# A change to a kernel

A Trainium2 kernel in raw Bass. Each change is traced through the code before it is run; then its result is given, and at the end why.

## The inputs

From the reference program:

~~~python
D_MODEL = 1024
BATCH = 1
SEQ = 512
DEPTH = 2
DEC_BATCH = 1
DEC_SEQ = 32
PAST_LEN = 1024
CHUNK = 64
KEY_BLOCK = 16
N_AB = (DEPTH + 1) // 2
N_C = DEPTH // 2
D_A = D_MODEL
P_A = 64
H_A = D_A // P_A
N_A = 128
G_A = 2
CONV_K = 4
CONV_DIM_A = D_A + 2 * G_A * N_A
H_B = 4
DK_B = D_MODEL // 2 // H_B
DV_B = D_MODEL // H_B
GLA_LOWRANK = 16
GLA_GATE_NORM = 16.0
HGRN_EXPAND = 128
H_C = D_MODEL // HGRN_EXPAND
DK_C = HGRN_EXPAND
DV_C = D_MODEL // H_C
D_C = H_C * DK_C
D_FF = 2816
EPS = 1e-6
TINY = 1e-30
IN_AB = D_A + CONV_DIM_A + H_A + 2 * H_B * DK_B + 2 * H_B * DV_B + GLA_LOWRANK
IN_C = 2 * D_C + 2 * H_C * DV_C
F32 = jnp.float32
kernel_name = 'hybrid_ssd_gla_hgrn2_macaron_stream'
~~~

The reference program's inputs, by name, type and shape:

~~~text
x_prompt: float32 [1, 512, 1024]
x_sample: float32 [1, 32, 1024]
state_ssm: float32 [1, 1, 16, 64, 128]
state_conv: float32 [1, 1, 3, 1536]
state_gla: float32 [1, 1, 4, 128, 256]
state_hgrn: float32 [1, 1, 8, 128, 128]
norm_ffn1: float32 [2, 1024]
ffn1_w_gu: float32 [2, 1024, 5632]
ffn1_w_down: float32 [2, 2816, 1024]
norm_mix: float32 [2, 1024]
ab_w_in: float32 [1, 1024, 5664]
ssm_conv_w: float32 [1, 4, 1536]
ssm_conv_b: float32 [1, 1536]
ssm_dt_bias: float32 [1, 16]
ssm_a_log: float32 [1, 16]
ssm_d: float32 [1, 16]
ssm_norm_w: float32 [1, 1024]
gla_w_gk: float32 [1, 16, 512]
gla_b_gk: float32 [1, 512]
gla_norm_w: float32 [1, 256]
ab_w_out: float32 [1, 2048, 1024]
c_w_in: float32 [1, 1024, 4096]
hgrn_lb_logits: float32 [1, 1024]
hgrn_norm_w: float32 [1, 128]
c_w_out: float32 [1, 1024, 1024]
norm_ffn2: float32 [2, 1024]
ffn2_w_gu: float32 [2, 1024, 5632]
ffn2_w_down: float32 [2, 2816, 1024]
norm_final: float32 [1024]
~~~

## The kernel

This version passes the check below. Parts that the changes do not touch are left out, as marked.

~~~python
from contextlib import ExitStack
import concourse.bass as bass
from concourse import mybir
F = mybir.dt.float32
FR = mybir.dt.float32r
I32 = mybir.dt.int32
ALU = mybir.AluOpType
ACT = mybir.ActivationFunctionType
ds = bass.ds
P = 128
D = 1024
KT = D // P
TP, TS = 512, 32
T = TP + TS
HT = T // 2
CH = 128
NC = TP // CH
# ... lines 18 to 30 left out
V_GN, V_HN, V_BG, V_LB = 128, 130, 131, 135
NV = 143
NORM_COL = [V_F1, V_MIX, V_F2, V_F1 + 8, V_MIX + 8, V_F2 + 8, V_FIN]
CONV = [8, 9, 10, 11] + list(range(KT))
OPEN = 5
ORDER = list(range(OPEN, KT)) + list(range(OPEN))
def dense_plan():
    phases, rows = [], []
# ... lines 39 to 62 left out
def build(nc, a, o):
    phases, unit_rows = dense_plan()
    plan = {name: (u, n, k) for name, u, n, k in phases}
    with ExitStack() as ctx:
        def sem(name):
            return ctx.enter_context(nc.semaphore(name))
        def at(name, shape, offset, dt=F):
            return nc.alloc_sbuf_tensor_at(name, [P] + list(shape), dt, offset=offset)
# ... lines 71 to 81 left out
        raw_at = [w[0] + s * 12 * P * 4 for s in range(4)]
        raw = [place(f"raw{s}", [12, P], w) for s in range(4)]
        whi_at = [w[0] + s * 12 * P * 4 for s in range(2)]
# ... lines 85 to 91 left out
        ACC = place("ACC", [T], w)
        assert 2 * T >= D
        ident = place("ident", [P], w)
        ones = place("ones", [P], w)
# ... lines 96 to 98 left out
        eps = place("eps", [1], w)
# ... lines 100 to 104 left out
        rows = place("rows", [3, P], w)
# ... lines 106 to 117 left out
        yout = place("yout", [NC + 1, D], w)
        YRS = place("YRS", [NC + 1], w)
        w = [free]
        DTG = place("DTG", [T], w)
        WGK = place("WGK", [512], w)
        keep_ab = w[0]
# ... lines 124 to 130 stand in the diff
        BC = place("BC", [4, T], w)
        XX = place("XX", [2, T], w)
        SZ = place("SZ", [2, T], w)
        XE = [place(f"XE{b}", [T + 6], w) for b in range(2)]
        CV = [place(f"CV{b}", [T + 3], w) for b in range(2)]
        XLAST = place("XLAST", [P], w)
        h0_at = w[0]
        H0 = place("H0", [KT, P], w)
        HIO = at("HIO", [KT, P], h0_at)
        HSIO = place("HSIO", [KT, P], w)
        LM = place("LM", [2, NC, CH], w)
        LMS = place("LMS", [2, TS], w)
# ... lines 143 to 145 left out
        EP = place("EP", [T], w)
        SS = place("SS", [NC + 1, P], w)
        DTT = place("DTT", [NC + 1, 48], w)
# ... lines 149 to 153 left out
        RY = place("RY", [T], w)
        CLST = place("CLST", [P], w)
        DCOL = place("DCOL", [KT], w)
        D16 = place("D16", [1], w)
# ... lines 158 to 163 stand in the diff
            m = {"xl_at": start}
            for n, s in dict(xl=[LV - 1, T], gw=[T]).items():
                m[n] = place(tag + n, s, w)
            m["qw_at"] = w[0]
            for n, s in dict(qw=[2, T], kw=[2, T], qe=[2, T], bw=[T], e1=[T], vw=[nv, TPAD], kd=[TPAD],
                             vt=[NC + 1, nv * P], kt=[NC + 1, P], att=[NC, CH], ac=[NC + 1, 32], s=[NC + 1, nv * P],
# ... lines 170 to 190 left out
        PD = ctx.enter_context(nc.psum_tensor("PD", [P, 4, 512], F))
        PM = ctx.enter_context(nc.psum_tensor("PM", [P, 4, 512], F))
# ... lines 193 to 196 left out
        def tile(x, m):
            return x[:, ds(m, 1), :].rearrange("p a t -> p (a t)")
        names = """hi_ready lo_ready unit_done pair_read consts_made rows_landed vec_psum vec_ready x_psum h_ready
# ... lines 200 to 206 stand in the diff
            kv_psum s_ready o_psum o_copied o_mean o_rstd o_scaled oh_ready head_out s0_landed sp_stored ss_stored
            g_scaled gs_ready go_made goh_ready gol_ready yt_psum yt_copied rows_late vec_late late_ready ssq_clear rs_col rs_diag rs_psum yf_ready y_col y_rs y_scaled ya_scaled""".split()
        S = {n: sem(n) for n in names}
# ... lines 210 to 229 left out
        def _(sp):
# ... lines 231 to 235 left out
            for col, name, pat, n in [
# ... lines 237 to 239 left out
                sp.dma_start(rows[col % P:col % P + n, col // P, :], a[name].rearrange(pat, p=P)).then_inc(S["rows_late"], 16)
# ... lines 241 to 279 left out
            sp.wait_ge(S["last_copied"], 1)
            sp.dma_start(o["conv_p"].rearrange("o b r (c p) -> (o b r c) p", p=P), CLST[0:36, :]).then_inc(S["last_stored"], 16)
            sp.dma_start(o["conv_s"].rearrange("o b r (c p) -> (o b r c) p", p=P), CLST[36:72, :]).then_inc(S["last_stored"], 16)
            sp.wait_ge(S["hout_copied"], KT)
            for dst, src in ((o["ssm_p"], HIO), (o["ssm_s"], HSIO)):
                for e in range(2):
                    sp.dma_start(dst.rearrange(ssm, e=2)[e * PA:(e + 1) * PA], src[e * PA:(e + 1) * PA, :, :]).then_inc(S["hout_stored"], 16)
# ... lines 287 to 408 left out
        def _(act):
            A = act.activation
            def logs_set():
                act.preload_act_table_set("natural_log_exp_and_others")
# ... lines 413 to 467 left out
            def last_outs(name, e):
# ... lines 469 to 485 left out
                A(yout[:, 3, :], yout[:, 3, :], ACT.Copy, scale=YRS[:, 3:4]).then_inc(S["ya_scaled"], 1)
                act.wait_ge(S["ya_scaled"], 1)
                act.dma_start(o["y_p"][0, 3 * CH:4 * CH, :], yout[:, 3, :]).then_inc(y_stored, 16)
            act.wait_ge(S["consts_made"], 1)
            for col, name, pat, n in [
# ... lines 491 to 494 left out
                act.dma_start(rows[col:col + n, 0, :], a[name].rearrange(pat, p=P)).then_inc(S["rows_landed"], 16)
# ... lines 496 to 499 left out
            def first_x(m):
                act.wait_ge(S["h_ready"], m + 1)
                A(XH[:, m, :], H[:, m, :], ACT.Copy, scale=vec[:, V_F1 + m:V_F1 + m + 1]).then_inc(S["xh_ready"], 1)
            def first_w(u):
                act.wait_ge(raw_landed[u], 16)
                A(whi[u][:, 0:KT, :], raw[u][:, 0:KT, :], ACT.Copy).then_inc(S["hi_ready"], 1)
# ... lines 506 to 529 left out
            A(RCOL[:, :], RCOL[:, :], ACT.Exp, scale=-0.5).then_inc(S["rs_col"], 1)
            act.wait_ge(S["rs_psum"], 1)
            A(RS[:, :], PM[:, 0:2, :].rearrange("p s t -> p (s t)")[:, 0:T], ACT.Copy).then_inc(S["rs_ready"], 1)
# ... lines 533 to 537 left out
            A(LB[:, 1, :], LB[:, 0, :], ACT.Exp).then_inc(S["lb_exp"], 1)
# ... lines 539 to 542 left out
            def weights(u):
                hi(u, 0, unit_rows[u])
            ub, ux, uy = plan["ab_bc"][0], plan["ab_xz"][0], plan["ab_outy0"][0]
# ... lines 546 to 554 left out
            def dt_log():
                act.wait_ge(S["dt_plus"], 1)
                A(DTW[0:HA, 4, :], DTW[0:HA, 3, :], ACT.Ln).then_inc(S["dt_log"], 1)
            def first_tap(k):
                act.wait_ge(S["row_placed"], k + 1)
                act.drain()
                A(CV[k % 2][:, :], XE[k % 2][:, 0:T + 3], ACT.Identity, scale=vec[:, V_CW + CONV[k]:V_CW + CONV[k] + 1],
                  bias=vec[:, V_CB + CONV[k]:V_CB + CONV[k] + 1]).then_inc(S["first_tap"], 1)
            def conv_silu(k):
                dst = BC[:, k, :] if k < 4 else XX[:, k % 2, :]
                act.wait_ge(S["conv_ready"], k + 1)
                A(dst[:, 0:TP], CV[k % 2][:, 0:TP], ACT.Silu)
                A(dst[:, TP:T], CV[k % 2][:, TP + 3:T + 3], ACT.Silu).then_inc(S["xc_ready"], 1)
            def z_silu(m):
                act.wait_ge(S["z_scaled"], m + 1)
                A(SZ[:, m % 2, :], SZ[:, m % 2, :], ACT.Silu).then_inc(S["sz_ready"], 1)
# ... lines 571 to 576 stand in the diff
                act.drain().then_inc(S["h0_ready"], 1)
            def b_rows():
                act.wait_ge(S["b_turned"], 1)
                for g in range(2):
                    A(BT[:, 0:NC, g, :], PM[:, 2 + g, :].rearrange("p (c n) -> p c n", c=NC), ACT.Copy)
                    A(BT[0:TS, NC, g, :], PM[0:TS, 1, (2 + g) * P:(3 + g) * P], ACT.Copy)
                act.drain().then_inc(S["bt_ready"], 1)
            def end_exps():
                act.wait_ge(S["end_diff"], 1)
                A(EE[:, :, :], EE[:, :, :], ACT.Exp)
                A(DE[:, 0:NC, :], DE[:, 0:NC, :], ACT.Exp)
                A(DE[0:TS, NC, :], DE[0:TS, NC, :], ACT.Exp)
                act.drain().then_inc(S["end_exp"], 1)
            def differences(j):
                act.wait_ge(S["cum_psum"], j + 1)
                for e in range(2):
# ... lines 593 to 617 stand in the diff
                act.wait_ge(S["y_weighted"], m + 1)
                A(YH[:, m, :], Y[:, m, :], ACT.Copy).then_inc(S["yh_ready"], 1)
            def gate_silus(m):
# ... lines 621 to 631 stand in the diff
                weights(ub + k + 2)
                first_tap(k)
                if k:
                    silu_set()
                    conv_silu(k - 1)
# ... lines 637 to 681 stand in the diff
            for m in range(4, KT):
                y_high(m)
            run("ab_outy1", lambda i, b: None)
            def heads(name, nh, m, g0, scale, t0):
# ... lines 686 to 691 left out
                def weights(h, b):
                    u = u0 + 4 * h + b
                    hi(u, 0, unit_rows[u])
# ... lines 695 to 700 left out
                def gate_logits(j):
                    absolute = m["kw"][:, j % 2, :]
                    act.wait_ge(S["gk_psum"], j + 1)
                    bias = vec[:, V_BG + j:V_BG + j + 1]
# ... lines 705 to 730 left out
                def decay(j):
                    act.wait_ge(S["b_ready"], j + g0 + 1)
                    A(e1[:, :], bw[:, :], ACT.Exp, scale=scale).then_inc(S["e1_ready"], 1)
                def end_decay(j):
                    for c in range(NC + 1):
                        t0, t1 = c * CH, (c + 1) * CH if c < NC else T
                        end = m["be"][:, c:c + 1] if gla else bw[:, t1 - 1:t1]
                        last = A(kd[:, t0:t1], bw[:, t0:t1], ACT.Exp, scale=-scale, bias=end)
                    last.then_inc(S["kd_exp"], 1)
                def exps(j, lo, up):
                    for n in range(lo, up):
                        act.wait_ge(S["tree_diff"], (LV - 1) * (j + g0) + (n + 1))
                        t = TP if n < 2 else T
                        A(m["xl"][:, n, 0:t], m["xl"][:, n, 0:t], ACT.Exp, scale=scale).then_inc(S["tree_exp"], 1)
# ... lines 745 to 777 left out
                def rstd(j):
# ... lines 779 to 781 left out
                    A(m["rh"][:, :], m["rh"][:, :], ACT.Exp, scale=-0.5).then_inc(S["o_rstd"], 1)
# ... lines 783 to 915 left out
        def _(dve):
            TT, STT, TSC = dve.tensor_tensor, dve.scalar_tensor_tensor, dve.tensor_scalar
# ... lines 918 to 1001 left out
            for m in range(KT):
# ... lines 1003 to 1005 left out
                STT(XL[:, m, :], H[:, m, :], vec[:, V_F1 + m:V_F1 + m + 1], XH[:, m, :].bitcast(F),
                    ALU.mult, ALU.subtract).then_inc(S["xl_ready"], 1)
# ... lines 1008 to 1012 left out
            TT(LB[:, 0, :], vec[:, V_LB:V_LB + KT], vec[:, V_LB:V_LB + KT], ALU.subtract).then_inc(S["lb_in"], 1)
# ... lines 1014 to 1033 left out
            ub, ux, uy = plan["ab_bc"][0], plan["ab_xz"][0], plan["ab_outy0"][0]
# ... lines 1035 to 1044 left out
            def taps(k):
                e, cv = XE[k % 2], CV[k % 2]
                dve.wait_ge(S["first_tap"], k + 1)
                for n in range(1, 4):
                    col = V_CW + CONV[k] + NXT * n
                    last = STT(cv[:, :], e[:, n:n + T + 3], vec[:, col:col + 1], cv[:, :], ALU.mult, ALU.add)
                    if n < 3:
                        dve.drain()
                last.then_inc(S["conv_ready"], 1)
# ... lines 1054 to 1064 left out
            def dt_plus():
                dve.wait_ge(S["dt_exp"], 1)
                TSC(d[3], d[2], 1.0, None, ALU.add).then_inc(S["dt_plus"], 1)
# ... lines 1068 to 1089 left out
            def dt_cumulated():
                TSC(d[5], DC[0:HA, :], DTW[0:HA, 7, 2:3], -1.0, ALU.mult, ALU.mult)
                dve.drain()
                dve.tensor_tensor_scan(d[3], d[6], d[5], 0.0, ALU.mult, ALU.add)
                dve.drain()
                dve.tensor_copy(DC[32:32 + HA, :], d[3])
                dve.drain()
                for c in range(NC + 1):
# ... lines 1098 to 1103 stand in the diff
                dve.tensor_copy(DTT[0:TS, NC, :], PM[0:TS, 0, 256:304])
                dve.tensor_copy(EE[:, :, :], PM[:, 0, 320:320 + (NC + 1) * HA].rearrange("p (c h) -> p c h", h=HA))
                dve.drain()
                TT(DE[:, 0:NC, :], EE[:, 0:NC, :], DTT[:, 0:NC, 32:48], ALU.subtract)
                TT(DE[0:TS, NC, :], EE[0:TS, NC, :], DTT[0:TS, NC, 32:48], ALU.subtract)
# ... lines 1109 to 1111 left out
                dve.drain().then_inc(S["end_diff"], 1)
            def chunk_masks():
                dve.wait_ge(S["cb_psum"], 1)
                for g in range(2):
                    TT(CBM[g][:, :, :], PM[:, 2 + g, :].rearrange("p (c t) -> p c t", c=NC), TRI[:, :].unsqueeze(1).broadcast_to([P, NC, CH]), ALU.mult)
                TT(CBS[0:TS, :, :], PM[0:TS, 1, 0:2 * TS].rearrange("p (g t) -> p g t", g=2),
                   TRI[0:TS, 0:TS].unsqueeze(1).broadcast_to([TS, 2, TS]), ALU.mult)
                dve.drain().then_inc(S["cb_masked"], 1)
                dve.wait_ge(S["end_exp"], 1)
                TT(DTE[:, 0:NC, :], DTT[:, 0:NC, 0:HA], DE[:, 0:NC, :], ALU.mult)
                TT(DTE[0:TS, NC, :], DTT[0:TS, NC, 0:HA], DE[0:TS, NC, :], ALU.mult)
# ... lines 1123 to 1130 stand in the diff
                    TT(dst[0:TS, NC, :].rearrange("p (e q) -> p e q", e=2), xs,
                       by[0:TS, NC, 2 * j:2 * j + 2].unsqueeze(2).broadcast_to([TS, 2, PA]), ALU.mult)
                dve.drain().then_inc(S["xd_made"], 1)
            def states(j):
                dve.wait_ge(S["bx_psum"], j + 1)
                dve.tensor_copy(SS[:, 0, :], PM[:, 2, 0:P])
# ... lines 1137 to 1147 left out
            def masked(j):
                dve.wait_ge(S["lm_exp"], j + 1)
                lm = LM[:, :, :, :].rearrange("p e c t -> p e (c t)")
                TT(lm, lm, CBM[j // 4][:, :, :].rearrange("p c t -> p (c t)").unsqueeze(1).broadcast_to([P, 2, TP]), ALU.mult)
                TT(LMS[0:TS, :, :], LMS[0:TS, :, :], CBS[0:TS, j // 4, :].unsqueeze(1).broadcast_to([TS, 2, TS]), ALU.mult)
                dve.drain().then_inc(S["lm_ready"], 1)
            def output(j):
                dve.wait_ge(S["y_psum"], j + 1)
# ... lines 1156 to 1169 stand in the diff
                dve.drain().then_inc(S["y_weighted"], 1)
            def y_low(m):
                dve.wait_ge(S["yh_ready"], m + 1)
                TT(YL[:, m, :], Y[:, m, :], YH[:, m, :].bitcast(F), ALU.subtract).then_inc(S["yl_ready"], 1)
            def part(b):
                dve.wait_ge(S["unit_done"], uy + b + 1 + CREDIT)
                residual(1, 1.0, False)(b, uy + b, b % 2)
                lo(uy + b + 2)
# ... lines 1178 to 1180 left out
                    dt_plus()
                if k == 3:
                    dt_softplus()
                taps(k)
# ... lines 1185 to 1195 stand in the diff
            masked(0)
            gate_row(1)
            output(0)
            row(6, ux + 4)
# ... lines 1200 to 1202 left out
            masked(1)
            gate_row(2)
            output(1)
            for m in range(3, KT):
# ... lines 1207 to 1236 stand in the diff
            y_low(4)
            norm(6)
            y_low(5)
            norm(7)
            y_low(6)
            y_low(7)
            run_low("ab_outy1", residual(1, 1.0, False), KT)
            def heads(name, nh, m, g0, weights, first, t0):
# ... lines 1245 to 1248 left out
                scale = 1.0 / 16.0
# ... lines 1250 to 1326 left out
                def levels(j, lo, up):
                    for n in range(lo, up):
                        dve.wait_ge(S["level_psum"], LV * (j + g0) + (n + 1))
                        src = PM[:, 2 + n % 2, 0:NC * 32].rearrange("p (c t) -> p c t", c=NC)
# ... lines 1331 to 1470 left out
                def part(m):
                    dve.wait_ge(S["unit_done"], u0 + m + 1 + CREDIT)
                    STT(two(H[:, m, :]), pair(u0 + m), 1.0, two(H[:, m, :]), ALU.mult, ALU.add)
                    dve.drain().then_inc(S["pair_read"], 1)
# ... lines 1475 to 1527 left out
        def _(pe):
            mm = pe.matmul
            def unit(ps, i, k, rh, rl, before=None, order=None):
                hold("pe", S["lo_ready"], 2 * i + (ps + 1 + CREDIT))
                hold("pe", S["pair_read"], 2 * i + (ps - 1 + CREDIT))
                for q, r in enumerate(order or range(k)):
                    for p, (wt, x) in enumerate(((whi, rh), (whi, rl), (wlo, rh))):
                        if before:
                            before(p, q)
                        for s in range(2):
                            last = mm(PD[:, 2 * (ps % 2) + s, 0:HT], wt[ps % 2][:, r, :], x[:, r, s * HT:(s + 1) * HT],
# ... lines 1539 to 1551 left out
            def unit_rows(ps, r0, r1, k, rh, rl):
# ... lines 1553 to 1555 left out
                for r in range(r0, r1):
                    for p, (wt, x) in enumerate(((whi, rh), (whi, rl), (wlo, rh))):
                        for s in range(2):
                            last = mm(PD[:, 2 * (ps % 2) + s, 0:HT], wt[ps % 2][:, r, :], x[:, r, s * HT:(s + 1) * HT],
                                      start=(p == 0 and r == 0), stop=(p == 2 and r == k - 1))
                if r1 == k:
                    last.then_inc(S["unit_done"], 1)
# ... lines 1563 to 1567 left out
            def mean_square(e):
                pe.wait_ge(S["acc_done"], 9 * e)
                for s in range(2):
                    last = mm(PM[:, s, 0:HT], ones[:, :], ACC[:, s * HT:(s + 1) * HT], start=True, stop=True)
                last.then_inc(S["ms_ready"], 1)
# ... lines 1573 to 1575 left out
            def turn_out(m):
# ... lines 1577 to 1582 left out
                pe.transpose(PM[0:TS, b + 1, 0:P], YF[:, m % 2, TP:T], ident[:, :]).then_inc(S["yt_psum"], 1)
# ... lines 1584 to 1602 left out
            pe.transpose(PD[:, 2, 0:P], rows[:, 0, :], ident[:, :]).then_inc(S["vec_psum"], 1)
            pe.wait_ge(x_landed[4], 16)
            def turn_x(m):
# ... lines 1606 to 1612 left out
                mm(PM[:, b + 1, 0:TS], xin[0:TS, NC, m * P:(m + 1) * P], ident[0:TS, 0:TS], start=True, stop=True).then_inc(S["x_psum"], 1)
# ... lines 1614 to 1617 left out
            def rms_columns():
# ... lines 1619 to 1622 left out
                mm(PM[:, 1, 0:TS], ones[0:TS, :], DG[0:TS, NC, 0:TS], start=True, stop=True).then_inc(S["rs_psum"], 1)
                pe.wait_ge(S["rows_late"], 16 * 5)
                for n in range(2):
                    last = pe.transpose(PM[:, 2, n * P:(n + 1) * P], rows[:, n + 1, :], ident[:, :])
                last.then_inc(S["vec_late"], 1)
# ... lines 1628 to 1641 left out
            run("ab_small", XH, XL, x_parts(1), lambda: mean_square(1))
            run("ab_bc", XH, XL)
            ux, uy = plan["ab_xz"][0], plan["ab_outy0"][0]
            def x_rows(m, r0, r1):
# ... lines 1646 to 1652 stand in the diff
                pe.wait_ge(S["small_landed"], 64)
                for m in range(KT):
                    last = mm(PM[:, 3, m:m + 1], SELP[m // 4][32:48, m % 4, :], D16[32:48, 0:1], start=True, stop=True)
                last.then_inc(S["d_psum"], 1)
                pe.wait_ge(S["rs_ready"], 2)
                pe.wait_ge(S["h0_landed"], 32)
                for m in range(KT):
                    last = pe.transpose(PM[:, m // 4, (m % 4) * P:(m % 4 + 1) * P], H0[:, m, :], ident[:, :])
                last.then_inc(S["h0_psum"], 1)
            def chunk_columns():
                pe.wait_ge(S["dt_placed"], 1)
                pe.wait_ge(S["h0_ready"], 1)
# ... lines 1665 to 1667 left out
                mm(PM[:, 0, 320:320 + (NC + 1) * HA], ones[32:48, :], CE[32:48, :, :].rearrange("p c h -> p (c h)"),
                   start=True, stop=True).then_inc(S["dct_psum"], 1)
                pe.wait_ge(S["xc_ready"], 4)
                for g in range(2):
                    for c in range(NC):
                        pe.transpose(PM[:, 2 + g, c * P:(c + 1) * P], BC[:, g, c * CH:(c + 1) * CH], ident[:, :])
                    last = pe.transpose(PM[0:TS, 1, (2 + g) * P:(3 + g) * P], BC[:, g, TP:T], ident[:, :])
                last.then_inc(S["b_turned"], 1)
            def chunk_pairs():
                pe.wait_ge(S["end_diff"], 1)
                pe.wait_ge(S["bt_ready"], 1)
                for g in range(2):
                    for c in range(NC):
                        cs = slice(c * CH, (c + 1) * CH)
                        mm(PM[:, 2 + g, cs], BC[:, g, cs], BC[:, 2 + g, cs], start=True, stop=True)
# ... lines 1683 to 1731 stand in the diff
                        mm(PM[es, 0, c * CH:(c + 1) * CH], XD[:, c, es], LM[:, e, c, :], start=True, stop=True)
                for e in range(2):
                    es = slice(e * PA, (e + 1) * PA)
# ... lines 1735 to 1807 stand in the diff
                nv = m["nv"]
                gla = nv == 2
                vt, kt, att, ac, s, si = (m[x] for x in ("vt", "kt", "att", "ac", "s", "si"))
                def logits(j):
                    if gla:
                        if j >= 2:
                            pe.wait_ge(S["o_copied"], j - 1)
                        for e in range(2):
                            last = mm(PM[:, e, 0:HT], WGK[32:48, j * P:(j + 1) * P], DTG[32:48, e * HT:(e + 1) * HT], start=True, stop=True)
                        last.then_inc(S["gk_psum"], 1)
                def turn(j, v):
                    if gla and v == 0:
                        pe.wait_ge(S["gk_read"], min(j + 2, nh))
                    if v == 1 and j >= 1:
                        pe.wait_ge(S["o_rstd"], j + g0)
                    if v < nv:
                        pe.wait_ge(S["st_ready"], 4 * (j + g0) + 3 + v)
                    else:
                        pe.wait_ge(S["kd_ready"], j + g0 + 1)
                    if v >= 2:
                        pe.wait_ge(S["turned_read"], (nv + 1) * j + (t0 + v - 1))
                    src, b = (m["vw"][:, v, :] if v < nv else m["kd"][:, :]), 2 * (v % 2)
                    for c in range(NC):
                        pe.transpose(PM[:, b, c * P:(c + 1) * P], src[:, c * CH:(c + 1) * CH], ident[:, :])
                    pe.transpose(PM[:, b + 1, 0:P], src[:, TP:TPAD], ident[:, :]).then_inc(S["turned"], 1)
                def level(j, n):
# ... lines 1834 to 1841 left out
                    if n < 2:
                        for k in range(TP // (2 * hf)):
                            t = 2 * hf * k
                            p = t % CH
                            last = mm(PM[p:p + hf, n, t + hf:t + 2 * hf], m["xl"][:, n, t:t + hf], m["xl"][:, n, t + hf:t + 2 * hf],
                                      start=True, stop=True)
                    else:
                        l, r = (m["xl"][:, n, :], m["xl"][:, n, :]) if hf else (m["kw"][:, j % 2, :], m["qw"][:, j % 2, :])
                        for k in range(T // 32):
                            t, p, c = 32 * k, 32 * (k % 4), 32 * (k // 4)
                            last = mm(PM[p:p + 32, 2 + n % 2, c:c + 32], l[:, t:t + 32], r[:, t:t + 32], start=True, stop=True)
                    last.then_inc(S["level_psum"], 1)
                def products(j, c0, c1):
# ... lines 1855 to 1859 left out
                    for c in range(c0, c1):
                        last = mm(PM[:, c // per, (c % per) * nv * P:(c % per + 1) * nv * P], kt[:, c, :], vt[:, c, :], start=True, stop=True)
                    if c1 == NC + 1:
                        last.then_inc(S["kv_psum"], 1)
                def outputs(j):
# ... lines 1865 to 1867 left out
                    for v in range(nv):
# ... lines 1869 to 1875 left out
                        last = mm(PM[:, 2, v * TS:(v + 1) * TS], si[:, vs], qe[:, TP:T], start=False, stop=True)
                    last.then_inc(S["o_psum"], 1)
                def squares(j):
                    pe.wait_ge(S["o_copied"], j + g0 + 1)
                    for e in range(2):
                        for v in range(nv):
                            last = mm(PM[:, 2 + e, 0:HT], ones[:, :], m["sq"][:, v, e * HT:(e + 1) * HT], start=(v == 0), stop=(v == nv - 1))
# ... lines 1883 to 1904 stand in the diff
                    rows(h, 1, 0, 2)
                    turn(j, 1)
                    rows(h, 1, 2, 4)
                    if gla:
                        turn(j, 2)
                def own(h, b, r0, r1):
# ... lines 1911 to 1949 left out
            def open_rows(h, b, r0, r1):
                r1 = min(r1, KT - 1)
                if r0 < r1:
                    if r0 < KT - 2:
                        split = min(r1, KT - 2)
                        unit_rows(plan["c_open"][0] + b, r0, split, KT - 1, COH, COL)
                        r0 = split
# ... lines 1957 to 1959 left out
            heads("ab_heads", 4, GM, 0, 0, gate_rows, None, lambda: pe.wait_ge(S["hout_copied"], KT))
# ... lines 1961 to 1973 left out
            for q in range(OPEN):
# ... lines 1975 to 1978 left out
                for p, (wt, x) in enumerate(((whi, COH), (whi, COL), (wlo, COH))):
                    for e in range(2):
                        last = mm(PD[:, 2 * ((ps + q) % 2) + e, 0:HT], wt[ps % 2][:, q, :], x[:, KT - 1, e * HT:(e + 1) * HT],
                                  start=(p == 0), stop=(p == 2))
                last.then_inc(S["last_done" if q < OPEN - 1 else "unit_done"], 1)
# ... lines 1984 to 1987 left out
            for c in range(NC + 1):
                n = CH if c < NC else TS
                last = mm(PD[0:n, 0, c:c + 1], ACC[:, c * CH:c * CH + n], ones[:, 0:1], start=True, stop=True)
            last.then_inc(S["y_col"], 1)
# ... lines 1992 to 2013 left out
~~~

## The check

Each version is built for the chip and then run in the instruction-level simulator with its race detector on. The run must end, and the outputs must be finite and agree with the reference within bounds. A version can fail by a data race, a semaphore race, a deadlock, NaN or inf, wrong values, a read of memory that it has not written, or a refusal by the build. The simulator fills memory that was never written with NaN and refuses most reads of bytes that still belong to an earlier tile.

## Change 1, to the kernel above

~~~diff
--- before.py
+++ after.py
@@ -124,7 +124,9 @@
         yh_at = w[0]
         YH = place("YH", [KT, T], w, FR)
         DTW = at("DTW", [8, T], yh_at)
-        SQ4 = at("SQ4", [4, T], yh_at + 4 * T * 4)
+        SQY = at("SQY", [2, T], yh_at + 4 * T * 4)
+        DCH = at("DCH", [T], yh_at + 6 * T * 4, FR)
+        DCL = at("DCL", [T], yh_at + 7 * T * 4, FR)
         yl_at = w[0]
         YL = place("YL", [KT, T], w, FR)
         Y = at("Y", [KT, T], yl_at)
@@ -158,6 +160,8 @@
         DC = LR
         SEL = [at(f"SEL{q}", [4, P], raw_at[q] + 8 * P * 4) for q in range(4)]
         SELP = [at(f"SELP{q}", [4, P], whi_at[q] + 8 * P * 4) for q in range(2)]
+        SELR = [at(f"SELR{q}", [4, P], raw_at[q] + 8 * P * 4, FR) for q in range(4)]
+        SELPR = [at(f"SELPR{q}", [4, P], whi_at[q] + 8 * P * 4, FR) for q in range(2)]
         CBM = [at(f"CBM{g}", [NC, P], wlo_at[g] + 8 * P * 4) for g in range(2)]
         def scan_memory(tag, start, nv):
             w = [start]
@@ -200,7 +204,7 @@
             xh_ready xl_ready sq_ready acc_done ms_ready rs_ready gate_scaled silu_done act_made ah_ready al_ready
             lowrank_landed lb_in lb_exp small_landed masks_made row_placed first_tap conv_ready xc_ready z_scaled sz_ready
             dt_in dt_exp dt_plus dt_log dt_placed last_rows last_psum last_copied last_stored d_psum selectors
-            dct_psum b_turned bt_ready end_diff end_exp cb_psum cb_masked cum_psum cum_read lm_exp ep_ready
+            dch_ready dcl_ready selectors_real pairs_real ep_psum y_summed dct_psum b_turned bt_ready end_diff end_exp cb_psum cb_masked cum_psum cum_read lm_exp ep_ready
             x_turned xd_made bx_psum hs_ready lm_ready y_psum y_read y_gated y_squared y_mean y_rstd
             y_weighted yh_ready yl_ready h0_psum h0_landed h0_ready hout_copied hout_stored scan_consts_made st_ready gk_psum pre_act forget_made clamped logs_made q_made g_taken far_placed att_ready last_done last_read b_ready e1_ready
             kd_exp kd_ready gk_read tree_diff tree_exp tree_made turned turned_read level_psum level_placed
@@ -571,6 +575,8 @@
             def first_states():
                 act.wait_ge(S["d_psum"], 1)
                 A(DCOL[:, :], PM[:, 3, 0:KT], ACT.Copy)
+                for q in range(2):
+                    A(SELPR[q][:, :, :], SELP[q][:, :, :], ACT.Copy)
                 act.wait_ge(S["h0_psum"], 1)
                 for b in range(2):
                     A(HSS[:, 512 * b:512 * b + 512], PM[:, b, :], ACT.Copy)
@@ -593,25 +599,36 @@
                     h = 32 + 2 * j + e
                     for c in range(NC):
                         A(LM[:, e, c, :], PM[:, e, c * CH:(c + 1) * CH], ACT.Relu, scale=-1.0, bias=DTT[:, c, h:h + 1])
-                    A(LMS[0:TS, e, :], PM[0:TS, 3, 64 + e * TS:64 + (e + 1) * TS], ACT.Relu, scale=-1.0, bias=DTT[0:TS, NC, h:h + 1])
                 act.drain().then_inc(S["cum_read"], 1)
-            def state_rows(j, bank=3):
-                A(HIO[:, j, :], PM[:, bank, P:2 * P], ACT.Copy)
-                A(HSIO[:, j, :], PM[:, bank, 2 * P:3 * P], ACT.Copy).then_inc(S["hout_copied"], 1)
+            def decays(j):
+                A(LM[:, :, :, :], LM[:, :, :, :], ACT.Exp, scale=-1.0)
+            def state_rows(j):
+                A(HIO[:, j, :], PM[:, 1, P:2 * P], ACT.Copy)
+                A(HSIO[:, j, :], PM[:, 1, 2 * P:3 * P], ACT.Copy).then_inc(S["hout_copied"], 1)
             def spreads(j):
-                A(EP[:, :], PM[:, 2:4, :].rearrange("p s t -> p (s t)")[:, 0:T], ACT.Exp)
+                act.wait_ge(S["ep_psum"], j + 1)
+                A(EP[:, :], PM[:, 0:2, :].rearrange("p s t -> p (s t)")[:, 0:T], ACT.Exp)
+                for e in range(2):
+                    h = 32 + 2 * j + e
+                    A(LMS[0:TS, e, :], PM[0:TS, 1, 64 + e * TS:64 + (e + 1) * TS], ACT.Relu, scale=-1.0, bias=DTT[0:TS, NC, h:h + 1])
                 if j:
                     state_rows(j - 1)
                 act.drain().then_inc(S["ep_ready"], 1)
-            def decays(j):
-                A(LM[:, :, :, :], LM[:, :, :, :], ACT.Exp, scale=-1.0)
                 A(LMS[0:TS, :, :], LMS[0:TS, :, :], ACT.Exp, scale=-1.0).then_inc(S["lm_exp"], 1)
+            def row_split():
+                act.wait_ge(S["dt_placed"], 1)
+                A(DCH[0:64, :], DC[0:64, :], ACT.Copy).then_inc(S["dch_ready"], 1)
+            def selectors_split():
+                act.wait_ge(S["selectors"], 2)
+                for q in range(4):
+                    A(SELR[q][:, :, :], SEL[q][:, :, :], ACT.Copy)
+                act.drain().then_inc(S["selectors_real"], 1)
             def square(j):
                 act.wait_ge(S["y_gated"], j + 1)
-                A(SQ4[:, j % 4, :], Y[:, j, :], ACT.Square).then_inc(S["y_squared"], 1)
+                A(SQY[:, min(j % 4, 1), :], Y[:, j, :], ACT.Square).then_inc(S["y_squared"], 1)
             def y_rstd(g):
                 act.wait_ge(S["y_mean"], g + 1)
-                A(RY[:, :], PM[:, 0:2, :].rearrange("p s t -> p (s t)")[:, 0:T], ACT.Ln, scale=2.0 / D, bias=eps[:, 0:1])
+                A(RY[:, :], PM[:, 2:4, :].rearrange("p s t -> p (s t)")[:, 0:T], ACT.Ln, scale=2.0 / D, bias=eps[:, 0:1])
                 act.drain()
                 A(RY[:, :], RY[:, :], ACT.Exp, scale=-0.5).then_inc(S["y_rstd"], 1)
             def y_high(m):
@@ -621,11 +638,11 @@
                 silu_set()
                 conv_silu(4 + m)
                 z_silu(m)
-                logs_set()
             def decay(j):
                 differences(j)
+                logs_set()
+                decays(j)
                 spreads(j)
-                decays(j)
             logs_set()
             dt_exps()
             for k in range(4):
@@ -637,45 +654,59 @@
                 if k == 2:
                     logs_set()
                     dt_log()
+            selectors_split()
             weights(ux + 2)
             first_tap(4)
             conv_silu(3)
+            first_states()
+            row_split()
             weights(ux + 3)
             conv_silu(4)
             z_silu(0)
             logs_set()
-            first_states()
             b_rows()
             end_exps()
-            for m in range(1, KT):
+            weights(ux + 4)
+            first_tap(5)
+            decay(0)
+            weights(ux + 5)
+            gate_silus(1)
+            weights(ux + 6)
+            first_tap(6)
+            decay(1)
+            square(0)
+            weights(ux + 7)
+            gate_silus(2)
+            decay(2)
+            for m in range(3, KT):
                 weights(ux + 2 * m + 2)
                 first_tap(4 + m)
-                if m < 3:
-                    decay(m - 1)
-                if m >= 2:
-                    square(m - 2)
+                square(m - 2)
+                if m == KT - 1:
+                    for n in range(4):
+                        y_high(n)
+                weights(ux + 2 * m + 3)
                 if m == 5:
                     y_rstd(0)
-                if m >= 6:
-                    y_high(2 * m - 12)
-                    y_high(2 * m - 11)
-                weights(ux + 2 * m + 3)
                 gate_silus(m)
-                if 2 <= m < KT - 1:
+                if m < KT - 1:
                     decay(m)
-            differences(KT - 1)
+            j = KT - 1
+            differences(j)
             weights(uy + 2)
-            spreads(KT - 1)
+            logs_set()
+            decays(j)
+            spreads(j)
             weights(uy + 3)
-            decays(KT - 1)
-            square(KT - 2)
-            for b in range(4, 7):
-                weights(uy + b)
-            square(KT - 1)
+            square(j - 1)
+            weights(uy + 4)
+            weights(uy + 5)
+            square(j)
+            weights(uy + 6)
+            act.wait_ge(S["last_psum"], 1)
+            state_rows(j)
+            A(CLST[:, :], PM[:, 1, 3 * P:4 * P], ACT.Copy).then_inc(S["last_copied"], 1)
             weights(uy + 7)
-            act.wait_ge(S["last_psum"], 1)
-            state_rows(KT - 1)
-            A(CLST[:, :], PM[:, 3, 3 * P:4 * P], ACT.Copy).then_inc(S["last_copied"], 1)
             weights(uy + 8)
             y_rstd(1)
             weights(uy + 9)
@@ -1098,6 +1129,9 @@
                     end = min((c + 1) * CH, T)
                     TSC(CE[32:48, c, :], ident[32:48, 32:48], DC[32:48, end - 1:end], None, ALU.mult)
                 dve.drain().then_inc(S["dt_placed"], 1)
+            def row_low():
+                dve.wait_ge(S["dch_ready"], 1)
+                TT(DCL[0:64, :], DC[0:64, :], DCH[0:64, :].bitcast(F), ALU.subtract).then_inc(S["dcl_ready"], 1)
             def chunk_columns():
                 dve.wait_ge(S["dct_psum"], 1)
                 dve.tensor_copy(DTT[:, 0:NC, :], PM[:, 0, 0:256].rearrange("p (c h) -> p c h", c=NC)[:, :, 0:48])
@@ -1123,8 +1157,8 @@
                 dve.drain()
             def inputs(j):
                 dve.wait_ge(S["x_turned"], j + 1)
-                x = PM[:, 0, :].rearrange("p (c e q) -> p c e q", c=NC, e=2)
-                xs = PM[0:TS, 1, 0:P].rearrange("p (e q) -> p e q", e=2)
+                x = PM[:, 2, :].rearrange("p (c e q) -> p c e q", c=NC, e=2)
+                xs = PM[0:TS, 3, 0:P].rearrange("p (e q) -> p e q", e=2)
                 for dst, by in ((XD, DTT), (XDE, DTE)):
                     TT(dst[:, 0:NC, :].rearrange("p c (e q) -> p c e q", e=2), x,
                        by[:, 0:NC, 2 * j:2 * j + 2].unsqueeze(3).broadcast_to([P, NC, 2, PA]), ALU.mult)
@@ -1156,14 +1190,20 @@
                 dve.wait_ge(S["ep_ready"], j + 1)
                 dve.wait_ge(S["xc_ready"], 4 + j + 1)
                 y = Y[:, j, :]
+                ep = EP[:, CH:T]
+                TT(ep, PM[:, 2:4, :].rearrange("p s t -> p (s t)")[:, CH:T], ep, ALU.mult)
                 STT(y, XX[:, j % 2, :], DCOL[:, j:j + 1], PM[:, 0:2, :].rearrange("p s t -> p (s t)")[:, 0:T], ALU.mult, ALU.add)
-                TT(EP[:, CH:T], PM[:, 2:4, :].rearrange("p s t -> p (s t)")[:, CH:T], EP[:, CH:T], ALU.mult)
                 dve.drain()
-                TT(y[:, CH:T], y[:, CH:T], EP[:, CH:T], ALU.add)
+                TT(y[:, CH:T], y[:, CH:T], ep, ALU.add)
                 dve.drain().then_inc(S["y_read"], 1)
                 dve.wait_ge(S["sz_ready"], j + 1)
                 TT(y, y, SZ[:, j % 2, :], ALU.mult)
                 dve.drain().then_inc(S["y_gated"], 1)
+            def add_square(j):
+                dve.wait_ge(S["y_squared"], j + 1)
+                if j % 4:
+                    TT(SQY[:, 0, :], SQY[:, 0, :], SQY[:, 1, :], ALU.add)
+                    dve.drain().then_inc(S["y_summed"], 1)
             def norm(m):
                 dve.wait_ge(S["y_rstd"], m // 4 + 1)
                 STT(Y[:, m, :], Y[:, m, :], vec[:, V_SN + m:V_SN + m + 1], RY[:, :], ALU.mult, ALU.mult)
@@ -1185,11 +1225,11 @@
             row(4, ux)
             dt_cumulated()
             taps(4)
+            row_low()
             gate_row(0)
-            dve.wait_ge(S["h0_ready"], 1)
             chunk_columns()
+            chunk_masks()
             row(5, ux + 2)
-            chunk_masks()
             taps(5)
             inputs(0)
             states(0)
@@ -1207,30 +1247,36 @@
                 if m > 3:
                     gate_row(m - 1)
                 inputs(m - 1)
+                if m == KT - 1:
+                    norm(2)
+                    norm(3)
                 states(m - 1)
-                if m >= 6:
-                    norm(2 * m - 12)
-                    norm(2 * m - 11)
+                masked(m - 1)
                 row(4 + m, ux + 2 * m)
-                masked(m - 1)
+                add_square(m - 2)
+                output(m - 1)
                 taps(4 + m)
-                if m >= 6:
-                    y_low(2 * m - 12)
-                    y_low(2 * m - 11)
-                output(m - 1)
+                if m == KT - 2:
+                    norm(0)
+                    norm(1)
             dve.sem_inc(S["last_rows"], 1)
             j = KT - 1
             gate_row(j)
             inputs(j)
+            for n in range(4):
+                y_low(n)
             part(0)
             states(j)
+            masked(j)
             part(1)
-            masked(j)
-            for b in range(2, 4):
-                part(b)
+            part(2)
+            add_square(j - 1)
             output(j)
-            for b in range(4, 7):
-                part(b)
+            part(3)
+            part(4)
+            add_square(j)
+            part(5)
+            part(6)
             norm(4)
             part(7)
             norm(5)
@@ -1646,7 +1692,9 @@
                 unit_rows(ux + 2 * m, r0, r1, KT, XH, XL)
             def z_rows(m, r0, r1):
                 unit_rows(ux + 2 * m + 1, r0, r1, KT, XH, XL)
-            def out_rows(b, r0, r1):
+            def out_rows(b, r0, r1, first=False):
+                if first:
+                    pe.wait_ge(S["yl_ready"], r1)
                 unit_rows(uy + b, r0, r1, 4, YH, YL)
             def first_states():
                 pe.wait_ge(S["selectors"], 2)
@@ -1683,49 +1731,55 @@
                     last = mm(PM[0:TS, 1, g * TS:(g + 1) * TS], BC[:, g, TP:T], BC[:, 2 + g, TP:T], start=True, stop=True)
                 last.then_inc(S["cb_psum"], 1)
             def state_turn(j):
-                pe.transpose(PM[:, 3, P:2 * P], SS[:, NC - 1, :], ident[:, :])
-                return pe.transpose(PM[:, 3, 2 * P:3 * P], SS[:, NC, :], ident[:, :])
+                pe.transpose(PM[:, 1, P:2 * P], SS[:, NC - 1, :], ident[:, :])
+                return pe.transpose(PM[:, 1, 2 * P:3 * P], SS[:, NC, :], ident[:, :])
+            def selector(h):
+                return SELR[h // 4][0:64, h % 4, :]
             def cumulated(j):
                 if j:
                     pe.wait_ge(S["y_read"], j)
                 else:
                     pe.wait_ge(S["cb_masked"], 1)
+                    pe.wait_ge(S["selectors_real"], 1)
+                    pe.wait_ge(S["dcl_ready"], 1)
                 for e in range(2):
-                    h = 2 * j + e
-                    sel = SEL[h // 4][0:64, h % 4, :]
-                    mm(PM[:, e, :], sel, DC[0:64, 0:TP], start=True, stop=True)
-                    mm(PM[:, 3, 64 + e * TS:64 + (e + 1) * TS], sel, DC[0:64, TP:T], start=True, stop=True)
+                    for x, src in ((0, DCH), (1, DCL)):
+                        last = mm(PM[:, e, :], selector(2 * j + e), src[0:64, 0:TP], start=(x == 0), stop=(x == 1))
+                last.then_inc(S["cum_psum"], 1)
+            def spread(j):
+                pe.wait_ge(S["cum_read"], j + 1)
+                sel = SELPR[j // 4][0:64, j % 4, :]
+                for out, by, ts in [(PM[:, 0, :], sel, slice(0, TP)), (PM[:, 1, 0:TS], sel, slice(TP, T))] + [
+                        (PM[:, 1, 64 + e * TS:64 + (e + 1) * TS], selector(2 * j + e), slice(TP, T)) for e in range(2)]:
+                    for x, src in ((0, DCH), (1, DCL)):
+                        last = mm(out, by, src[0:64, ts], start=(x == 0), stop=(x == 1))
                 if j:
-                    state_turn(j - 1)
-                mm(PM[:, 2, :], SELP[j // 4][0:64, j % 4, :], DC[0:64, 0:TP], start=True, stop=True)
-                mm(PM[:, 3, 0:TS], SELP[j // 4][0:64, j % 4, :], DC[0:64, TP:T], start=True, stop=True).then_inc(S["cum_psum"], 1)
+                    last = state_turn(j - 1)
+                last.then_inc(S["ep_psum"], 1)
             def turn(j):
-                pe.wait_ge(S["cum_read"], j + 1)
                 pe.wait_ge(S["xc_ready"], 4 + j + 1)
+                if j >= 5:
+                    pe.wait_ge(S["y_rstd"], 1)
                 for c in range(NC):
-                    pe.transpose(PM[:, 0, c * P:(c + 1) * P], XX[:, j % 2, c * CH:(c + 1) * CH], ident[:, :])
-                pe.transpose(PM[0:TS, 1, 0:P], XX[:, j % 2, TP:T], ident[:, :]).then_inc(S["x_turned"], 1)
+                    pe.transpose(PM[:, 2, c * P:(c + 1) * P], XX[:, j % 2, c * CH:(c + 1) * CH], ident[:, :])
+                pe.transpose(PM[0:TS, 3, 0:P], XX[:, j % 2, TP:T], ident[:, :]).then_inc(S["x_turned"], 1)
             def products(j):
                 pe.wait_ge(S["xd_made"], j + 1)
-                pe.wait_ge(S["ep_ready"], j + 1)
                 for c in range(NC):
                     mm(PM[:, 2, c * P:(c + 1) * P], BT[:, c, j // 4, :], XDE[:, c, :], start=True, stop=True)
                 mm(PM[:, 3, 0:P], BT[0:TS, NC, j // 4, :], XDE[0:TS, NC, :], start=True, stop=True).then_inc(S["bx_psum"], 1)
             def mean(g):
-                pe.wait_ge(S["y_squared"], 4 * g + 4)
-                for b, ts in ((0, slice(0, TP)), (1, slice(TP, T))):
-                    for q in range(4):
-                        last = mm(PM[:, b, 0:ts.stop - ts.start], ones[:, :], SQ4[:, q, ts], start=(q == 0), stop=(q == 3))
-                last.then_inc(S["y_mean"], 1)
+                pe.wait_ge(S["y_summed"], 3 * g + 3)
+                mm(PM[:, 2, :], ones[:, :], SQY[:, 0, 0:TP], start=True, stop=True)
+                mm(PM[:, 3, 0:TS], ones[:, :], SQY[:, 0, TP:T], start=True, stop=True).then_inc(S["y_mean"], 1)
             def outputs(j):
                 pe.wait_ge(S["hs_ready"], j + 1)
                 cg = BC[:, 2 + j // 4, :]
                 for c in range(1, NC):
                     mm(PM[:, 2, c * CH:(c + 1) * CH], SS[:, c - 1, :], cg[:, c * CH:(c + 1) * CH], start=True, stop=True)
                 mm(PM[:, 3, 0:TS], HSS[:, j * P:(j + 1) * P], cg[:, TP:T], start=True, stop=True)
+                pe.wait_ge(S["ep_ready"], j + 1)
                 pe.wait_ge(S["lm_ready"], j + 1)
-                if j >= 4:
-                    pe.wait_ge(S["y_rstd"], 1)
                 for c in range(NC):
                     for e in range(2):
                         es = slice(e * PA, (e + 1) * PA)
@@ -1735,73 +1789,79 @@
                     last = mm(PM[es, 1, 0:TS], XD[0:TS, NC, es], LMS[0:TS, e, :], start=True, stop=True)
                 last.then_inc(S["y_psum"], 1)
             x_rows(0, 0, KT)
-            z_rows(0, 0, 4)
+            z_rows(0, 0, 3)
             first_states()
-            z_rows(0, 4, KT)
-            x_rows(1, 0, 2)
+            z_rows(0, 3, KT)
+            x_rows(1, 0, 1)
             chunk_columns()
-            x_rows(1, 2, 5)
+            x_rows(1, 1, 4)
             chunk_pairs()
-            x_rows(1, 5, KT)
+            x_rows(1, 4, KT)
             z_rows(1, 0, 1)
             cumulated(0)
-            z_rows(1, 1, 4)
+            z_rows(1, 1, 2)
             turn(0)
+            z_rows(1, 2, 4)
+            spread(0)
             z_rows(1, 4, 6)
             products(0)
             z_rows(1, 6, KT)
             x_rows(2, 0, 2)
             outputs(0)
-            x_rows(2, 2, 5)
+            x_rows(2, 2, 6)
             cumulated(1)
-            x_rows(2, 5, KT)
+            x_rows(2, 6, KT)
             z_rows(2, 0, 1)
             turn(1)
-            z_rows(2, 1, 4)
+            z_rows(2, 1, 3)
+            spread(1)
+            z_rows(2, 3, 4)
             products(1)
             z_rows(2, 4, 7)
             outputs(1)
             z_rows(2, 7, KT)
             for m in range(3, KT):
                 j = m - 1
-                x_rows(m, 0, 2)
+                x_rows(m, 0, 1)
+                if j == 5:
+                    pe.wait_ge(S["y_read"], j)
+                    mean(0)
                 cumulated(j)
-                x_rows(m, 2, 5)
+                x_rows(m, 1, 3)
                 turn(j)
-                x_rows(m, 5, KT)
-                z_rows(m, 0, 1)
+                x_rows(m, 3, 5)
+                spread(j)
+                x_rows(m, 5, 6)
                 products(j)
-                z_rows(m, 1, 3)
-                if j == 4:
-                    mean(0)
-                z_rows(m, 3, 5)
+                x_rows(m, 6, KT)
+                z_rows(m, 0, 3)
                 outputs(j)
-                z_rows(m, 5, KT)
+                z_rows(m, 3, KT)
             j = KT - 1
-            pe.wait_ge(S["yl_ready"], 4)
-            out_rows(0, 0, 2)
+            out_rows(0, 0, 1, True)
             cumulated(j)
-            out_rows(0, 2, 4)
+            out_rows(0, 1, 3, True)
+            turn(j)
+            out_rows(0, 3, 4, True)
             out_rows(1, 0, 2)
-            turn(j)
-            out_rows(1, 2, 4)
-            out_rows(2, 0, 2)
+            spread(j)
+            out_rows(1, 2, 3)
             products(j)
-            out_rows(2, 2, 4)
-            out_rows(3, 0, 4)
-            out_rows(4, 0, 1)
+            out_rows(1, 3, 4)
+            out_rows(2, 0, 4)
+            out_rows(3, 0, 2)
             outputs(j)
-            out_rows(4, 1, 4)
-            out_rows(5, 0, 4)
-            out_rows(6, 0, 2)
+            out_rows(3, 2, 4)
+            out_rows(4, 0, 4)
             pe.wait_ge(S["y_read"], KT)
             pe.wait_ge(S["last_rows"], 1)
             state_turn(j)
-            pe.transpose(PM[:, 3, 3 * P:4 * P], XLAST[:, :], ident[:, :]).then_inc(S["last_psum"], 1)
+            pe.transpose(PM[:, 1, 3 * P:4 * P], XLAST[:, :], ident[:, :]).then_inc(S["last_psum"], 1)
+            out_rows(5, 0, 4)
+            out_rows(6, 0, 2)
+            mean(1)
             out_rows(6, 2, 4)
-            out_rows(7, 0, 2)
-            mean(1)
-            out_rows(7, 2, 4)
+            out_rows(7, 0, 4)
             run("ab_outy1", YH[:, 4:KT, :], YL[:, 4:KT, :], parts_of(S["yh_ready"], S["yl_ready"], 4, 4))
             def heads(name, nh, m, g0, t0, rows, before=None, after_first=None):
                 u0 = plan[name][0]
@@ -1883,22 +1943,18 @@
                     last.then_inc(S["o_mean"], 1)
                 def tree(j, h, rows):
                     level(j, 0)
-                    rows(h, 2, 0, 1)
                     level(j, 1)
-                    rows(h, 2, 1, 2)
+                    rows(h, 2, 0, 2)
                     level(j, 2)
-                    rows(h, 2, 2, 3)
                     level(j, 3)
-                    rows(h, 2, 3, 4)
+                    rows(h, 2, 2, 4)
                     level(j, 4)
-                    rows(h, 2, 4, 5)
                     products(j, 0, NC)
                     level(j, 5)
-                    rows(h, 2, 5, 6)
+                    rows(h, 2, 4, 6)
                     level(j, 6)
-                    rows(h, 2, 6, 7)
                     level(j, 7)
-                    rows(h, 2, 7, 8)
+                    rows(h, 2, 6, 8)
                     products(j, NC, NC + 1)
                 def turns(j, h, rows):
                     turn(j, 0)
~~~

### Trace

1. The diff, in order.
- SQ4 becomes SQY `[2, T]`. DCH and DCL (FR) take rows 6 and 7 of the YH bytes, which DTW also covers.
- SELR and SELPR are FR views over SEL and SELP.
- New semaphores: dch_ready, dcl_ready, selectors_real, pairs_real, ep_psum, y_summed.
- ACT: SELP is converted in first_states; LMS and EP are read from banks 0-1 after ep_psum; row_split and selectors_split are new; the square slots change; y_rstd reads banks 2-3; the order of calls changes.
- DVE: row_low and add_square are new; inputs reads banks 2-3; a wait on h0_ready goes; norm, y_low, masked and part move.
- PE: cumulated is split into cumulated and spread; turn and mean go to banks 2-3; out_rows gains a yl_ready wait; the interleaving changes; the later tree only regroups its rows.

2. New tiles. YH spans 8 rows of T. SQY is rows 4-5, DCH row 6, DCL row 7, so the total is 8 and nothing spills. dt_cumulated reads `DTW[0:HA, 7, 2:3]`; DCH is written after `act.wait_ge(S["dt_placed"], 1)`, which follows that read, and DCL after dch_ready. `y_high(4..7)` overwrites these rows only after y_rstd(1), hence after mean(1) and the last spread. Closed.

3. Are the FR operands written under that name? SELR comes from the ACT copies before selectors_real, SELPR before the h0_ready drain, DCH from ACT, DCL from DVE's TT. PE waits selectors_real and dcl_ready in `cumulated(0)`, and h0_ready in chunk_columns. SELP's fp32 reader (the D16 matmuls) ends at d_psum, which ACT awaits before converting. SEL's fill lies in lines left out, before selectors reaches 2. pairs_real is never used, which is harmless.

4. PSUM groups. In cumulated each of banks 0 and 1 gets one group, start at x=0 and stop at x=1. In spread, bank 1 holds columns 0:32, 64:96, 96:128, and the transposes at 128:384; each group stops before the next starts. The Trainium skill's PSUM page says `first_mm` clears bits and not data, so finished columns survive.

5. Can PE overwrite banks 0-1 while ACT reads them? spread awaits `cum_read >= j+1`; outputs awaits `ep_ready >= j+1`, whose drain follows the EP, LMS and state_rows reads; the next cumulated awaits `y_read >= j`. Banks 2-3: turn(j) follows cumulated's y_read wait, products awaits xd_made, outputs awaits hs_ready, and turn(5) awaits y_rstd after mean(0). No collision there.

6. The removed DVE wait on h0_ready: DVE's chunk_columns awaits dct_psum, which PE raises after its own h0_ready wait. The order survives through PE.

7. SQY as a ring. square(0) fills slot 0 and square(1) slot 1. At m=3, `add_square(1)` precedes `output(2)`, so `square(2)`, waiting y_gated 3, starts after slot 1 was read. At m=5, add_square(3) makes y_summed 3, which meets mean(0)'s `3 * g + 3`. square(4) rewrites slot 0 at ACT m=6, after y_rstd(0) awaited y_mean. Closed.

8. Progress on the first trips. ACT does first_states, row_split, weights(ux+3), conv_silu(4), z_silu(0), b_rows, end_exps. DVE's row_low needs row_split, which needs only d_psum and h0_psum from PE (after z_rows(0,0,3)) and dt_placed. PE's chunk_pairs needs bt_ready; DVE's chunk_masks needs cb_psum and end_exp; `cumulated(0)` needs cb_masked. Each waits on something earlier, so no cycle.

9. A middle trip, m=5 and 6. ACT blocks in `y_rstd(0)` at m=5 until PE's mean(0) at m=6. PE needs hi weights ux+12, issued at the head of ACT m=5, and y_read 5 from DVE `output(4)`. That needs decay(4) and gate_silus(4), both in ACT m=4, and add_square(3), fed by square(3) ahead of y_rstd. It proceeds.

10. m=7. DVE runs `norm(0)` and `norm(1)` at the end of m=6, `norm(2)` and `norm(3)` after inputs(6). ACT's y_high(0..3) awaits y_weighted 1..4 and raises yh_ready to 4. It depends on row(11) through first_tap(11), which DVE reaches once PE finishes x_rows(7). Does anything here raise yl_ready? The loop's old `y_low(2 * m - 12)` and `y_low(2 * m - 11)` are deleted, so yl_ready is 0 on leaving the loop.

11. The last trip, j=7. DVE: `gate_row(j)`, `inputs(j)`, then `for n in range(4): y_low(n)`. inputs(7) opens with `dve.wait_ge(S["x_turned"], j + 1)`, needing 8. x_turned is raised once per turn, so 8 needs PE's turn(7). PE: `out_rows(0, 0, 1, True)`, `cumulated(j)`, `out_rows(0, 1, 3, True)`, `turn(j)`. With first set, out_rows does `pe.wait_ge(S["yl_ready"], r1)`: at least 1 on the first call and 3 on the second, both ahead of turn(7).

12. Can either side be released another way? yl_ready rises only in y_low, as `.then_inc(S["yl_ready"], 1)`. The printed calls are y_low(0..3) behind inputs(7) and y_low(4..7) later still. ACT raises neither semaphore. DVE and PE each run their own stream in order, so a blocked wait lets nothing later past. PE stands at yl_ready 1 with value 0; DVE stands at x_turned 8 with value 7. ACT, at `differences(7)`, waits for cum_psum 8 behind PE. The cycle is PE turn(7) → y_low(0) → inputs(7) → turn(7), independent of timing. In the old code y_low(0..3) ran inside the loop, ahead of inputs(7).

13. Weighing. Banks, FR operands, square slots and the early waits hold on the printed lines. The cycle of step 11 arises on every schedule, and no earlier fault was found. The forecast is that the run stops with PE, DVE and ACT waiting for ever near the last head pair.

Verdict before the run: it deadlocks (chance of passing: 3 in 100).

### Result

The version deadlocked.

~~~text
DeadlockException: Deadlock detected!
simulate(): machine quiescent with 17 timeline(s) still parked — deadlock:
  core 0 I-10790: parked on SemWait { wait: SyncWait { sync_type: semaphore, id: 173, ant_name: Some("yl_ready"), wait_mode: sem_ge_imm, wait_value: Some(1), wait_reg: None }, receive_overhead_ns: 12 }
  core 0 I-1535: parked on SemWait { wait: SyncWait { sync_type: semaphore, id: 102, ant_name: Some("unit_done"), wait_mode: sem_ge_imm, wait_value: Some(101), wait_reg: None }, receive_overhead_ns: 8 }
  core 0 I-2607: parked on SemWait { wait: SyncWait { sync_type: semaphore, id: 156, ant_name: Some("cum_psum"), wait_mode: sem_ge_imm, wait_value: Some(8), wait_reg: None }, receive_overhead_ns: 8 }
  core 0 I-476: parked on SemWait { wait: SyncWait { sync_type: semaphore, id: 101, ant_name: Some("lo_ready"), wait_mode: sem_ge_reg, wait_value: None, wait_reg: Some("SP_tmp_473") }, receive_overhead_ns: 0 }
[cut]
~~~

## Trying a fix

Steps 11 and 12 found this fault: the `yl_ready` wait for 1 is `out_rows(0, 0, 1, True)`, and the `cum_psum` wait for 8 is `differences(7)` behind it. The list of parked waits is cut. A repair must run `y_low(0..3)` ahead of `inputs(7)`.

~~~diff
--- before.py
+++ after.py
@@ -1263,7 +1263,7 @@
             j = KT - 1
             gate_row(j)
-            inputs(j)
             for n in range(4):
                 y_low(n)
+            inputs(j)
             part(0)
             states(j)
~~~

`y_low(0..3)` waits only for `yh_ready` 1 to 4. ACT raises those after `norm(0..3)`, all ahead on DVE, so `yl_ready` reaches 4 without `turn(7)`. PE can then pass `out_rows` and turn the last pair. Counts and tiles do not change. The main risk is a second fault in the tail that the deadlock hid: bank 1 now carries the last rows. The drain in `y_rstd(1)` orders those reads before `y_high(4)`. Chance of passing: 87 in 100.

The patched version passed the check.

The run confirms the cycle and its repair in the simulator; the patched version was not run on a chip. The try also rested on lines left out, such as the opening lines of `unit_rows`, which the pass covers in the simulator. The patch cures the fault and keeps the change. It gives up the chance for `inputs(7)` to start before the four `y_low` calls. "A repair must run `y_low(0..3)` ahead of `inputs(7)`" is too strong: moving `cumulated(7)` and `turn(7)` ahead of `out_rows(0, 0, 1, True)` would also break the cycle.

## Why change 1 failed

The rule comes from the code: each engine runs its own stream in order, so waits that form a cycle across streams can never be met. Before the change, the loop's `y_low` calls put these increments ahead of the last `inputs`, and that order protected PE's wait. A chip would hang too, since the Trainium skill's hang page names an unsatisfiable set of semaphore waits as a usual cause.

The trace in hindsight. The forecast of a deadlock was right. Steps 10 to 12 decided it, and they hold against the message. Its printed part shows the waits of PE and ACT; DVE's wait for `x_turned` 8 is read from the code.

Step 3 leaned on SEL's fill in lines left out, and steps 4 to 9 on bank, ring and wait order. The patched version changes only the order of the `y_low` loop and `inputs(j)`, so its pass fits those closings in the simulator, though no run tested any of them alone. The trace named no second fault, and the run showed none.

To carry over. When a call that raises a semaphore is moved later in its engine's stream, list every wait that now stands ahead of it, and check that none can be met only, directly or through other engines, by an instruction that stands behind a wait that needs that call's increment.
